# A change to a kernel

A Trainium2 kernel in raw Bass. Each change is traced through the code before it is run; then its result is given, and at the end why.

## The inputs

From the reference program:

~~~python
D_MODEL = 1024
BATCH = 1
SEQ = 256
DEPTH = 1
HEAD_DIM = 64
A_Q_HEADS = 8
A_KV_HEADS = 2
A_WINDOW = 128
B_GROUPS = ((128, 1), (512, 4), (2048, 16))
B_HEADS_PER_GROUP = 8
A_WIDTH = A_Q_HEADS * HEAD_DIM
B_WIDTH = B_HEADS_PER_GROUP * HEAD_DIM
N_BRANCHES = 2
N_BUCKETS = 32
MAX_DISTANCE = 1024
REL_HEADS = A_Q_HEADS + len(B_GROUPS) * B_HEADS_PER_GROUP
PROJ_SIZES = (A_WIDTH, A_KV_HEADS * HEAD_DIM, A_KV_HEADS * HEAD_DIM,
              len(B_GROUPS) * B_WIDTH, len(B_GROUPS) * B_WIDTH, len(B_GROUPS) * B_WIDTH,
              A_WIDTH, B_WIDTH, N_BRANCHES * D_MODEL)
IN_WIDTH = sum(PROJ_SIZES)
EPS = 1e-6
NEG_INF = -1e30
DEPTH_2 = 2
BRANCH_W = D_MODEL // 2
N_BRANCH = 3
NSA_HEADS = 8
NSA_GROUPS = 2
NSA_HPG = NSA_HEADS // NSA_GROUPS
NSA_DH = BRANCH_W // NSA_HEADS
NSA_KV = NSA_GROUPS * NSA_DH
CMP_BLOCK = 32
CMP_STRIDE = 16
CMP_HIDDEN = 2 * NSA_DH
SEL_BLOCK = 64
SEL_TOPK = 8
WINDOW = 512
Q_BLOCK = 128
RET_HEADS = 4
RET_DK = RET_DV // 2
def setup_inputs(seed=0):
    out = dict(first_inputs(seed))
    for name, value in second_inputs(seed + 1).items():
        if name != "x":
            out[name + "_2"] = value
    return out
def setup_inputs(seed=0):
    import zlib
    import numpy as np
    out = dict(_drawn_inputs(seed))
    spreads = {}
    factors = {'norm_gain': 8.0,
     'q_norm_a': 8.0,
     'k_norm_a': 8.0,
     'q_norm_b': 8.0,
     'k_norm_b': 8.0,
     'sink_a': 8.0,
     'b_merge': 8.0,
     'cmp_pe_k_2': 29.328,
     'ret_gn_2': 23.12,
     'conv_b_2': 162.706,
     'conv_ln_b_2': 51.696,
     'rel_table_2': 8.0,
     'norm_mix_2': 8.0,
     'cmp_w1_k_2': 8.0,
     'cmp_w2_k_2': 8.0,
     'cmp_pe_v_2': 8.0,
     'cmp_w1_v_2': 8.0,
     'cmp_w2_v_2': 8.0,
     'conv_w_2': 5.464,
     'conv_ln_g_2': 50.353,
     'norm_mlp_2': 8.0}
    for name, (base, spread) in spreads.items():
        noise = np.random.default_rng([zlib.crc32(name.encode()), seed]).standard_normal(out[name].shape)
        drawn = base * np.exp(spread * noise) if base else spread * noise
        out[name] = jnp.asarray(drawn.astype(out[name].dtype))
    for name, factor in factors.items():
        out[name] = (out[name] * factor).astype(out[name].dtype)
    return out
~~~

## The kernel

This version passes the check below. Parts that the changes do not touch are left out, as marked.

~~~python
from contextlib import ExitStack
import numpy as np
import concourse.bass as bass
from concourse import mybir
F32 = mybir.dt.float32
F32R = mybir.dt.float32r
ALU = mybir.AluOpType
ACT = mybir.ActivationFunctionType
AX = mybir.AxisListType
P = 128
TOKENS, D = 256, 1024
NB = TOKENS // P
KC = D // P
HD = 64
H = 8
HALF = 4 * 512
PAIRS = [0, 4, 1, 5, 2, 6, 3, 7]
SLOTS = 6
HI_SLOTS = 3
# ... lines 20 to 27 left out
TOEP = 3 * P
RUN = 2 * P
A_ROW, B_ROW = 2 * 3 * RUN, 2 * 5 * RUN
ROW = A_ROW + B_ROW + 512
# ... lines 32 to 41 left out
NORMED = ["qa", "kava", "qb0", "qb1", "qb2", "kb0", "kb1", "kb2"]
# ... lines 43 to 45 left out
FIRST_WIDE = ["ga", "gb", "mg0", "mg1", "mg2", "mg3"]
# ... lines 47 to 59 left out
FIRST_HALVES = halves_of(FIRST_PANELS, ())
# ... lines 61 to 63 left out
def transposed(name):
    return [f"{name}{b}" for b in range(NB)]
def by_columns(name):
    return [f"{name}{b}{i}" for i in range(2) for b in range(NB)]
def units_first():
    return [("A", h, 1) for h in PAIRS] + [("B", h, 2) for h in range(H)]
# ... lines 70 to 85 left out
def make_plan(panels, steps, slots, extra):
    steps = list(steps)
    plan = {}
    for p in panels:
        for s in range(KC):
            at = []
            if s in slots and steps:
                step = steps.pop(0)
                if step:
                    at.append(step)
            plan[p, s] = at + [(e, 0) for e in extra.get((p, s), [])]
    assert not steps
    return plan
FIRST_PLAN = make_plan(FIRST_WIDE, pair_steps(units_first(), 0), range(KC), {("mg2", 3): ["yA"]})
# ... lines 100 to 107 left out
def plan_tiles(plan, units):
    out = []
    for steps in plan.values():
        for e, u, *g in steps:
            if e == "S":
                out += [score_tile(units[2 * u + i], g[0]) for i in range(2)]
            elif e == "T":
                out += [f"T{units[u][0]}{units[u][1]}{g}" for g in range(units[u][2])]
            elif e in ("R0", "R2"):
                out += [e, f"R{int(e[1]) + 1}"]
            elif e in ("rot", "oR", "cv", "cz", "y", "yA"):
                out += transposed(e)
# ... lines 120 to 128 stand in the diff
def last_half(name, p, halves):
    i = [h for h, _ in halves].index(name)
    return p.startswith("cmpH") or all(q != p for _, q in halves[i + 1:])
def used_before(name, halves):
    i = [h for h, _ in halves].index(name)
# ... lines 134 to 136 left out
class Turns:
    def __init__(self, names, buffers, before=None):
        self.before = before or [0] * buffers
        self.at, count = {}, list(self.before)
        start = sum(self.before)
        for i, n in enumerate(names):
            b = (start + i) % buffers
            self.at[n] = (b, count[b])
            count[b] += 1
        self.after = count
        self.each = [c - b for c, b in zip(count, self.before)]
class Part:
    def __init__(self, tiles, panels, halves, high, names, l):
        self.turns = dict(tile=tiles, panel=panels, half=halves, high=high)
        self.halves = names
        self.l = l
    def turn(self, kind, name):
        t = self.turns[kind]
        b, before = t.at[name]
        return b, before if self.l is None else self.l * t.each[b] + before
# ... lines 157 to 166 left out
def area_map(sizes):
    at, end = {}, 0
    for name, size in sizes:
        at[name] = (end, end + size)
        end += size
    return at, end
AREA_1, END_1 = area_map([
# ... lines 174 to 178 left out
BUCKETS = 32
# ... lines 180 to 184 left out
def within(name, skip, size):
    at = AREA_2[name][0] + skip
# ... lines 187 to 198 left out
LOW_OF_BRANCH = (AREA_2["yc"], AREA_2["brT_lo"], within("L", 0, 1024))
# ... lines 200 to 204 left out
AREA = max(END_1, END_2)
def block_kernel(nc, a, out):
    ctx = ExitStack()
    with ctx:
        def sb(name, *shape):
            return ctx.enter_context(nc.sbuf_tensor(name, [P, *shape], F32))
        def sem(name):
            return ctx.enter_context(nc.semaphore(name))
# ... lines 213 to 216 left out
        ring, ring_lo = both_types("ring", SLOTS + HI_SLOTS, HALF)
        hT_hi = ctx.enter_context(nc.sbuf_tensor("hT_high", [P, KC, TOKENS], F32R))
        hT_lo = ctx.enter_context(nc.sbuf_tensor("hT_low", [P, KC, TOKENS], F32R))
# ... lines 220 to 229 left out
        area, area_r = both_types("area", AREA)
# ... lines 231 to 237 left out
        def head_bias(kind, head, odd):
            at, n = (0, 3) if kind == "A" else (A_ROW, 5)
# ... lines 240 to 245 left out
        def one(name):
            if name == "sga":
                return decay[:, :, :].rearrange("p h t -> p (h t)")
            s, e = AREA_1[name]
            return area[:, s:e]
# ... lines 251 to 253 left out
        def parts(name, at, n):
            s = name[0] + at
            return area_r[:, s:s + n]
# ... lines 257 to 278 left out
        low = stat[:, 223:224]
        rstd_sq = st(232, 2)
        rstd_half = st(234, 2)
        ident_loaded = sem("identity_loaded")
# ... lines 283 to 291 stand in the diff
        par_loaded = sem("layer_parameters_loaded")
        bmerge_loaded = sem("merge_bias_loaded")
        gain_loaded = sem("norm_gain_loaded")
        x_high = sem("operand_high_part_ready")
        En_loaded = sem("layer_bias_loaded")
        E_loaded = [sem(f"head_bias{i}_loaded") for i in range(2)]
        E_used = sem("head_bias_used")
        half_loaded = [sem(f"half{i}_loaded") for i in range(SLOTS)]
        half_used = sem("half_used")
        high_ready = sem("high_part_ready")
# ... lines 302 to 360 left out
        part_1 = Part(TILES_1, PANELS_1, HALVES_1, HIGH_1, FIRST_HALVES, None)
# ... lines 362 to 380 left out
        def width_of(name):
            return 4 * 280 if name.startswith("vsg") else 4 * 256 if name.startswith("kava") else HALF
        def places(part, n):
            if n < len(part.halves):
                name = part.halves[n][0]
                slot, before = part.turn("half", name)
                return name, slot, before, part.turns["high"].at[name][0]
            name = LAYER_HALVES[n - len(part.halves)][0]
            slot, before = HALVES_2.at[name]
            if part.l is not None:
                before = part.l * HALVES_2.each[slot] + (HALVES_2.each[slot] + before)
            return name, slot, before, HIGH_2.at[name][0]
        def past_end(part, n):
            return part.l == LAYERS - 1 and n >= len(part.halves)
        def round_half(act, part, n):
            if past_end(part, n):
                return
            name, slot, before, hi = places(part, n)
            if n >= HI_SLOTS:
# ... lines 400 to 408 stand in the diff
        def round_after(act, part, *used):
            for half in used:
                round_half(act, part, index_of(part, half) + HI_SLOTS)
        def low_half(g, part, n):
            if past_end(part, n):
                return
# ... lines 415 to 423 stand in the diff
            g.wait_ge(high_ready, count(part, len(FIRST_HALVES), N_HALVES, n + 1))
            g.tensor_tensor(ring_lo[:, slot, 0:w], ring[:, slot, 0:w], ring_lo[:, SLOTS + hi, 0:w], ALU.subtract).then_inc(low_ready, 1)
        def next_ready(part, i, b):
            return (0 if part.l is None else 4 * (part.l + 1)) + 2 * i + b + 1
        def sorted_columns(t, i, b):
            return t[:, 4 * i:4 * i + 4, :].rearrange("p k (i b s) -> p k b i s", b=NB, s=2)[:, :, b]
        def first_branch_parts(t):
            if t == 0:
                return (parts(AREA_1["qaT"], 0, 1024).rearrange("p (c t) -> p c t", c=4),
                        decay_r[:, :, :])
            return [parts(AREA_1["qbT"], 1024 * i, 1024).rearrange("p (c t) -> p c t", c=4) for i in range(2)]
        def branch_parts(i):
            return [parts(at, skip, 1024).rearrange("p (c t) -> p c t", c=4)
                    for at, skip in ((AREA_2["brT"], 1024 * i), (LOW_OF_BRANCH[i], 0))]
        def hidden_parts():
            return [parts(AREA_2["ffT"], 8192 * i, 8192).rearrange("p (k t) -> p k t", k=32) for i in range(2)]
# ... lines 440 to 443 left out
        def tile_sem(part, name):
            return tile_evicted[part.turn("tile", name)[0]]
        def panel_sem(part, name):
            return panel_evicted[part.turn("panel", name)[0]]
# ... lines 448 to 458 left out
        def normed_out(v, part, i):
# ... lines 460 to 487 left out
            v.sem_inc(y_ready, 1)
# ... lines 489 to 514 left out
                v.drain()
                for b in range(NB):
                    to = heads_of_group(y[:, b, :], i)
                    e = v.tensor_tensor(to, to, heads_of_group(yc[:, b, :], i), ALU.add)
                e.then_inc(y_ready, 1)
# ... lines 520 to 531 stand in the diff
                if i >= SLOTS:
                    wait_used(sp, part, part.halves[i - SLOTS][0])
                w = width_of(name)
                sp.dma_start(ring[:, slot, 0:w], source[:, 0:w]).then_inc(half_loaded[slot], 16)
            def load_first(i):
                name = FIRST_HALVES[i][0]
                load_half(part_1, name, a["w_first"][i])
# ... lines 539 to 548 stand in the diff
                load_first(i)
            sp.wait_ge(rows_stored, 16 * 3)
            Es = one("E").rearrange("p (s j) -> p s j", s=2)
            def load_bias(n):
                if n >= 2:
                    sp.wait_ge(E_used, n - 1)
                if n < 4:
                    for i in range(2):
                        for odd in range(2):
                            sp.dma_start(Es[odd:P:2, n % 2, i * TOEP:(i + 1) * TOEP], head_bias("A", n + 4 * i, odd))\
                              .then_inc(E_loaded[n % 2], 16)
                else:
                    for odd in range(2):
                        sp.dma_start(Es[odd:P:2, n % 2, 0:5 * P], head_bias("B", n - 4, odd)).then_inc(E_loaded[n % 2], 16)
            names = [h for h, _ in FIRST_HALVES]
# ... lines 564 to 567 left out
            sp.wait_ge(squares, NB)
            wait_done(sp, tile_done, part_1, "tile", "x11")
            sp.dma_start(x[:, :, :], a["x"].rearrange("(b p) d -> p b d", p=P)).then_inc(x_again, 16)
            used_at = {}
            for slot, steps in enumerate(FIRST_PLAN.values()):
# ... lines 573 to 585 left out
            sp.wait_ge(group_done, 4)
            sp.dma_start(two("En").rearrange("p (h j) -> p h j", h=H), toeplitz()).then_inc(En_loaded, 16)
            sp.dma_start(two("gain"), a["gains"][0].partition_broadcast(P)).then_inc(gain_loaded, 16)
            wait_done(sp, panel_done, part_1, "panel", "br01")
            sp.dma_start(decay[:, :, :], a["decay"]).then_inc(decay_loaded, 16)
            for i in range(SLOTS):
                name = LAYER_HALVES[i][0]
                slot = HALVES_2.at[name][0]
                wait_used(sp, part_1, FIRST_HALVES[len(FIRST_HALVES) - SLOTS + i][0])
                sp.dma_start(ring[:, slot, :], a["w_layers"][i]).then_inc(half_loaded[slot], 16)
            for l in range(LAYERS):
                part = layer(l)
                for i, (name, p) in enumerate(LAYER_HALVES):
                    if i >= SLOTS:
                        load_half(part, name, a["w_layers"][l * N_HALVES + i])
                    if name == "down0/6":
                        sp.wait_ge(squared, l * 8 + 8)
                        sp.dma_start(two("gain"), a["gains"][l + 1].partition_broadcast(P)).then_inc(gain_loaded, 16)
# ... lines 604 to 606 left out
                sp.wait_ge(panel_done[b], before + 1)
                sp.dma_start(par[:, :], a["par"][l + 1]).then_inc(par_loaded, 16)
                for i in range(SLOTS):
                    name = LAYER_HALVES[i][0]
                    slot = HALVES_2.at[name][0]
                    wait_used(sp, part, LAYER_HALVES[len(LAYER_HALVES) - SLOTS + i][0])
                    sp.dma_start(ring[:, slot, :], a["w_layers"][l * N_HALVES + (N_HALVES + i)]).then_inc(half_loaded[slot], 16)
            for b in range(NB):
                sp.wait_ge(result_ready, b + 1)
                sp.dma_start(out.rearrange("(b p) d -> b p d", p=P)[b], tok[:, b, :]).then_inc(stored, 16)
            sp.wait_ge(stored, 32)
            sp.wait_ge(par_loaded, 16 * LAYERS)
            for s in range(SLOTS):
                sp.wait_ge(half_loaded[s], 16 * (HALVES_2.after[s] + (LAYERS - 1) * HALVES_2.each[s]))
        @block.tensor
        def _(pe):
# ... lines 623 to 650 left out
            def rows_out(part, name, of, halves, width=512, plan=None, step=None, ready=None, after={}):
                ps, done = panel_for(part, name)
                for i, half in enumerate(halves):
                    if ready:
                        ready(i)
                    hi, lo = (w[:, 0:4 * width].rearrange("p (k n) -> p k n", k=4) for w in wait_parts(part, half))
# ... lines 657 to 672 left out
            def columns_out(part, name):
                ps, done = panel_for(part, name)
                for i in range(2):
                    hi, lo = (w.rearrange("p (k n) -> p k n", k=KC) for w in wait_parts(part, f"{name}/{i}"))
# ... lines 677 to 683 left out
            def columns_out_by_chunks(part, name, before_last, after):
                ps, done = panel_for(part, name)
                for group in range(2):
                    if group:
                        before_last()
                    for i in range(2):
                        hi, lo = (w.rearrange("p (k n) -> p k n", k=KC) for w in wait_parts(part, f"{name}/{i}"))
# ... lines 691 to 700 left out
            def turn(part, name, source, n=4, rows=P):
                ps, done = tile_for(part, name)
                for i in range(n):
                    mm = pe.transpose(ps[0:rows, i * P:(i + 1) * P], source(i), ident[:, :])
                mm.then_inc(done, 1)
            def turn_columns(part, name, rows, i, ready, base):
                pe.wait_ge(ready, base + (i + 1))
                for b in range(NB):
                    turn(part, f"{name}{b}{i}", lambda c: rows[:, b, (4 * i + c) * P:(4 * i + c + 1) * P])
# ... lines 710 to 712 left out
            def project_merged(part, branch, of, last_chunk, base):
                rows_out(part, branch, of, [f"{branch}/0"], after={2: lambda: turn_columns(part, "m", tok, 0, merged, base)})
# ... lines 715 to 717 left out
            def turn_next(part, i, b):
                pe.wait_ge(h_ready, next_ready(part, i, b))
                turn(part, f"n{b}{i}", lambda c: tok[:, b, (4 * i + c) * P:(4 * i + c + 1) * P])
            def turn_next_at(part, i, at):
                return {at + b: lambda b=b: turn_next(part, i, b) for b in range(NB)}
# ... lines 723 to 727 left out
            two_halves = lambda n: [f"{n}/0", f"{n}/1"]
            part = part_1
            onehot = parts(AREA_1["onehot"], 0, ROW)[0:2 * BUCKETS + 1, :].rearrange("p (t j) -> p t j", t=9)
            tabs = parts(AREA_1["tabs_parts"], 0, 40)[0:2 * BUCKETS + 1, :]
# ... lines 732 to 738 stand in the diff
                def product(k, of, w, first=False, last=False):
                    for b in range(NB):
                        mm = pe.matmul(ps[:, b, :], of[:, k, b * P:(b + 1) * P], w[:, k % 4, :], start=first, stop=last)
                    return mm
                for i in range(2):
                    ks = range(4 * i, 4 * i + 4)
                    low, high = (ring_lo[:, s, :].rearrange("p (k n) -> p k n", k=4)
                                 for s in (part.turn("half", f"qa/{i}")[0], SLOTS + part.turn("high", f"qa/{i}")[0]))
                    pe.wait_ge(x_high, 2 * i + NB)
                    if i == 0:
                        pe.wait_ge(first_high, 1)
                    else:
# ... lines 751 to 760 stand in the diff
                    if i == 0:
                        pe.wait_ge(first_low, 1)
                    else:
                        pe.wait_ge(low_ready, 2)
                    for k in ks:
                        if k == 2:
                            pe.wait_ge(low_ready, 1)
# ... lines 768 to 776 stand in the diff
                pe.matmul(ps[0:H, :], tabs[:, t * H:(t + 1) * H], onehot[:, i, :], start=True, stop=True).then_inc(done, 1)
            staged = tok[:, :, :].rearrange("p b (s n) -> p b s n", s=2)
            def turn_heads(n):
                p = NORMED[n]
                for b in range(NB):
                    pe.wait_ge(head_normed, NB * n + b + 1)
                    turn(part, f"{p}{b}", lambda c: staged[:, b, n % 2, c * P:(c + 1) * P], n=1 if p == "kava" else 4)
            for n, p in enumerate(FIRST_PANELS[:11]):
                between = {k: lambda i=i: head_bias_row(i) for (q, k), i in BIAS_AT.items() if q == p}
                if p == "qb0":
                    between[5] = lambda: turn_heads(0)
                if p == "qa":
                    first_panel()
                else:
                    rows_out(part, p, of_h, two_halves(p), 256 if p == "kava" else 512, after=between)
                if 2 <= n <= len(NORMED):
                    turn_heads(n - 1)
            qaT, kaT = one("qaT").rearrange("p (c t) -> p c t", c=4), one("kaT")
            qbT = one("qbT").rearrange("p (g c t) -> p g c t", g=3, c=4)
            kbT = one("kbT").rearrange("p (g c t) -> p g c t", g=3, c=4)
            va = one("va").rearrange("p (b n) -> p b n", b=2)
            vb = one("vb").rearrange("p (g b n) -> p g b n", g=3, b=2)
            def head_rows(h):
                s = HD * (h // 4)
                return slice(s, s + HD), h % 4
# ... lines 802 to 824 left out
            def open_group(u, base):
                if u % GROUP == 0 and (base is not None or u):
                    pe.wait_ge(group_evicted, u // GROUP if base is None else base + u // GROUP)
# ... lines 828 to 880 left out
            for l in range(LAYERS):
# ... lines 882 to 903 left out
                def compress(i):
                    name, half = (("cmpHk", "w1k"), ("cmpHv", "w1v"))[i]
# ... lines 906 to 965 left out
                def step_layer(e, u, g=0):
                    kind, h, _ = units[u]
# ... lines 968 to 1053 left out
                def turn_last(b):
                    pe.wait_ge(z_ready, l * NB + b + 1)
                    turn(part, f"z{b}1", lambda c: x[:, b, (4 + c) * P:(5 + c) * P])
# ... lines 1057 to 1066 left out
        def _(act):
            def row_squares(b, n):
                return act.activation(tok[:, b, :], x[:, b, :], ACT.Square, accum_out=ss[:, b:b + 1]).then_inc(squares, 1)
            def evict_next(part, i, b):
                ps = tile_of(act, part, f"n{b}{i}")
                act.activation(hT_hi[:, 4 * i:4 * i + 4, b * P:(b + 1) * P], ps[:, :].rearrange("p (c t) -> p c t", c=4),
                               ACT.Copy).then_inc(x_high, 1)
            def finish_next(part):
                for b in range(NB):
                    act.wait_ge(h_ready, next_ready(part, 1, b))
                    if b:
                        act.wait_ge(squares, 2 + 4 * (0 if part.l is None else part.l + 1) + b)
                    act.activation(two("sq")[:, 0:D], x[:, b, :], ACT.Square, accum_out=ss[:, b:b + 1]).then_inc(squares, 1)
# ... lines 1080 to 1089 stand in the diff
            def evict_x(i, b):
                ps = tile_of(act, part, f"x{b}{i}")
                for c in range(4):
# ... lines 1093 to 1110 stand in the diff
            rows_b = rows[:, A_ROW:A_ROW + B_ROW].rearrange("p (s g j) -> p g s j", s=2, g=5)
            def evict_bias_row(t):
                ps = tile_of(act, part, f"bias{t}")
                if t == 8:
                    to, of = rows[:, A_ROW + B_ROW:ROW], ps[0:H, :]
                else:
                    to = rows_a[:, t] if t < 3 else rows_b[:, t - 3]
                    of = ps[0:H, :].rearrange("p (s j) -> p s j", s=2)
                act.activation(to, of, ACT.Copy).then_inc(tile_sem(part, f"bias{t}"), 1)
            def store_bias_rows():
                for last_tile, s, e in ((2, 0, A_ROW), (7, A_ROW, A_ROW + B_ROW), (8, A_ROW + B_ROW, ROW)):
                    for t in range(last_tile - 2, last_tile + 1):
                        b, before = part.turn("tile", f"bias{t}")
                        act.wait_ge(tile_evicted[b], before + 1)
                    act.dma_start(bias_rows[:, s:e], rows[:, s:e]).then_inc(rows_stored, 16)
            squares_of = one("L").rearrange("p (b n) -> p b n", b=4)
            gain = dict(qa=0, kava=1, qb0=2, qb1=2, qb2=2, kb0=3, kb1=3, kb2=3)
            def evict_heads(n):
                p = NORMED[n]
# ... lines 1130 to 1162 left out
            def step_first(e, u, g=0):
# ... lines 1164 to 1170 left out
                elif e == "T":
                    PT = one("PT").rearrange("p (s g j) -> p s g j", s=2, g=2)[:, u % 2]
                    if u >= 2:
                        wait_products(act, part, u - 2)
                    for g in range(n):
                        ps = tile_of(act, part, f"T{kind}{h}{g}")
                        act.activation(PT[:, g, :], ps[:, :], ACT.Copy).then_inc(tile_sem(part, f"T{kind}{h}{g}"), 1)
                elif e == "V" and u + 2 < len(units):
                    exp_first(u + 2)
            for n, p in enumerate(FIRST_PANELS[:17]):
                for s in range(KC):
                    if s == 4:
                        round_after(act, part, f"{p}/0")
                    elif s == 6 and p == "qb0":
                        evict_heads(0)
                    if (p, s) in BIAS_AT:
                        evict_bias_row(BIAS_AT[p, s])
                    for e in FIRST_PLAN.get((p, s), []):
                        step_first(*e)
# ... lines 1190 to 1197 stand in the diff
                        if n >= 1:
                            act.wait_ge(head_sum, NB * (n - 1) + b + 1)
                        act.activation(squares_of[:, b, 0:w], ps[:, b, 0:w], ACT.Square, scale=rstd[:, b:b + 1]).then_inc(head_sq, 1)
                elif p in ("vb0", "vb1", "vb2"):
                    g = int(p[2])
                    to = one("vb").rearrange("p (g b n) -> p g b n", g=3, b=2)
                    for b in range(NB):
                        act.activation(to[:, g, b, :], ps[:, b, :], ACT.Identity, scale=rstd[:, b:b + 1]).then_inc(panel_sem(part, p), 1)
                elif p in ("ga", "gb"):
                    to = one("mgt").rearrange("p (c b n) -> p c b n", c=4, b=2)[:, :, 1, :]
                    for b in range(NB):
                        act.activation(to[:, b + 2 * (p == "gb"), :], ps[:, b, :], ACT.Tanh, scale=rstd_half[:, b:b + 1]).then_inc(gate_tanh, 1)
                else:
                    c = int(p[2])
                    to = one("mgt").rearrange("p (c b n) -> p c b n", c=4, b=2)
                    src = tok[:, :, :].rearrange("p b (s n) -> p b s n", s=2)
                    if c == 0:
                        bg, before = part.turn("panel", "gb")
                        act.wait_ge(panel_evicted[bg], before * 2 + 2)
                    for b in range(NB):
# ... lines 1218 to 1224 stand in the diff
            def evict_merged(part, i):
                for b in range(NB):
                    ps = tile_of(act, part, f"m{b}{i}")
                    if part.l is None:
                        to, of = sorted_columns(hT_hi, i, b), ps[:, :].rearrange("p (c i s) -> p c i s", c=4, s=2)
                    else:
                        to, of = hT_hi[:, 4 * i:4 * i + 4, b * P:(b + 1) * P], ps[:, :].rearrange("p (c t) -> p c t", c=4)
                    act.activation(to, of, ACT.Copy, scale=0.5).then_inc(merged_high, 1)
            round_after(act, part, "br00/0", "br01/0", "br10/0")
            evict_merged(part, 0)
            round_after(act, part, "br11/0")
            evict_merged(part, 1)
            round_after(act, part, "wo0/0", "wo0/1", "wo1/0")
# ... lines 1238 to 1240 left out
            round_after(act, part, "wo1/1")
            for l in range(LAYERS):
                part = layer(l)
                tz = two("tz").rearrange("p (b n) -> p b n", b=2)
                round_after(act, part, "gr/0")
# ... lines 1246 to 1270 left out
                def step_layer(e, u, g=0):
                    kind, h, _ = units[u]
# ... lines 1273 to 1276 left out
                    elif e == "T":
# ... lines 1278 to 1281 left out
                        act.activation(PT, ps[:, 0:3 * P], ACT.Copy).then_inc(tile_sem(part, f"T{kind}{h}0"), 1)
# ... lines 1283 to 1313 left out
                    elif e == "PcT":
                        ps = tile_of(act, part, "PcT")
                        act.activation(two("PcT"), ps[:, :], ACT.Copy).then_inc(tile_sem(part, "PcT"), 1)
                    elif e == "y":
                        for b in range(NB):
                            ps = tile_of(act, part, f"y{b}")
                            act.activation(branch_parts(0)[0][:, :, b * P:(b + 1) * P], ps[:, :].rearrange("p (c t) -> p c t", c=4),
                                           ACT.Copy, scale=0.5).then_inc(y_high, 1)
# ... lines 1322 to 1370 left out
                for i in range(FF_PANELS):
                    round_after(act, part, f"ff{i}/0")
                    act.wait_ge(squares_full, l * 8 + (i + 1))
                    act.activation(hidden_parts()[0][:, 4 * i:4 * i + 4, :], sq[:, i % 2, :].rearrange("p (k t) -> p k t", k=4),
                                   ACT.Copy).then_inc(squares_high, 1)
# ... lines 1376 to 1388 left out
        def _(v):
            part = part_1
            v.memset(one("tabs")[2 * BUCKETS:2 * BUCKETS + 1, :], 1.0).then_inc(pad_ready, 1)
# ... lines 1392 to 1400 left out
            def bias_table_parts():
                whole, split = one("tabs"), parts(AREA_1["tabs_parts"], 0, 40)
                first_copy, second_copy, mask = slice(0, BUCKETS), slice(BUCKETS, 2 * BUCKETS), slice(2 * BUCKETS, 2 * BUCKETS + 1)
                v.wait_ge(table_loaded, 16 * 4)
                v.tensor_copy(split[first_copy, :], whole[first_copy, :]).then_inc(table_parts, 1)
                v.tensor_copy(split[mask, :], whole[mask, :]).then_inc(table_parts, 1)
                v.tensor_copy(split[second_copy, :], whole[second_copy, :])
                v.drain()
                v.tensor_tensor(split[second_copy, :], whole[second_copy, :], split[second_copy, :], ALU.subtract).then_inc(table_parts, 1)
            lows = [0]
            def lows_to(part, half):
                until = index_of(part, half) + HI_SLOTS + 1
                for n in range(lows[0], until):
                    low_half(v, part, n)
                lows[0] = until
# ... lines 1416 to 1426 left out
            def outputs_low(part, name, to, scale, base):
                for b in range(NB):
                    ps = tile_of(v, part, f"{name}{b}")
                    v.wait_ge(y_high, base + (b + 1))
                    bs = slice(b * P, (b + 1) * P)
                    v.scalar_tensor_tensor(to[1][:, :, bs], ps[:, :].rearrange("p (c t) -> p c t", c=4), scale,
                                           to[0][:, :, bs], ALU.mult, ALU.subtract).then_inc(tile_sem(part, f"{name}{b}"), 1)
            def low_tile(part, name, i, b, scale):
                ps = tile_of(v, part, f"{name}{b}{i}")
                ks, bs = slice(4 * i, 4 * i + 4), slice(b * P, (b + 1) * P)
                if part.l is None:
                    lo, of, hi = sorted_columns(hT_lo, i, b), ps[:, :].rearrange("p (c i s) -> p c i s", c=4, s=2), sorted_columns(hT_hi, i, b)
                else:
                    lo, of, hi = hT_lo[:, ks, bs], ps[:, :].rearrange("p (c t) -> p c t", c=4), hT_hi[:, ks, bs]
                v.scalar_tensor_tensor(lo, of, scale, hi, ALU.mult, ALU.subtract).then_inc(tile_sem(part, f"{name}{b}{i}"), 1)
# ... lines 1442 to 1445 left out
            def first_low_tile(i, b):
                v.wait_ge(x_high, 2 * i + b + 1)
                ps = tile_of(v, part, f"x{b}{i}")
                bs = slice(b * P, (b + 1) * P)
                for c in range(4):
                    k = 4 * i + c
# ... lines 1452 to 1469 stand in the diff
            squares_of = one("L").rearrange("p (b n) -> p b n", b=4)
            staged = tok[:, :, :].rearrange("p b (s n) -> p b s n", s=2)
            units = units_first()
            Es = one("E").rearrange("p (s j) -> p s j", s=2)
            def bias_of(u):
                return u // 2 if u < H else u - 4
            def logits_group(u, g):
                kind, h, n = units[u]
                L = one("L").rearrange("p (s b j) -> p s b j", s=2, b=2)[:, u % 2]
# ... lines 1479 to 1486 left out
                for b in range(NB):
                    init = first[:, 12 + h:13 + h] if kind == "A" else low
                    if g == 0:
                        at = backwards(P * (1 - b), TOKENS, end=TOEP * (1 + (u % 2 if kind == "A" else 0)))
                    else:
                        at = backwards(0, TOKENS, end=5 * P)
# ... lines 1493 to 1503 left out
                if kind == "B" or u % 2 == 1:
                    v.sem_inc(E_used, 1)
# ... lines 1506 to 1514 left out
            for n, p in enumerate(FIRST_PANELS[:17]):
                for s in range(KC):
                    if s == 2 and n >= 1:
                        lows_to(part, f"{FIRST_PANELS[n - 1]}/1")
                    elif s == 6:
# ... lines 1520 to 1525 stand in the diff
                        v.wait_ge(head_sq, NB * n + b + 1)
                        if n >= 1:
# ... lines 1528 to 1535 stand in the diff
                        if n >= 2:
                            tile_of(v, part, f"{NORMED[n - 2]}{b}")
                        e = v.scalar_tensor_tensor(staged[:, b, n % 2, 0:nh * HD].rearrange("p (h d) -> p h d", d=HD),
                                                   ps[:, b, 0:nh * HD].rearrange("p (h d) -> p h d", d=HD), rstd[:, b:b + 1],
                                                   hr[:, b, 0:nh].unsqueeze(2).broadcast_to([P, nh, HD]), ALU.mult, ALU.mult)
                        e.then_inc(head_normed, 1)
                        if p == "kava":
                            va = one("va").rearrange("p (b n) -> p b n", b=2)
                            v.tensor_scalar(va[:, b, :], ps[:, b, P:2 * P], rstd[:, b:b + 1], None, ALU.mult)\
                             .then_inc(panel_sem(part, p), 1)
                    if p != "kava":
                        for b in range(NB):
                            v.wait_ge(head_normed, NB * n + b + 1)
                            v.sem_inc(panel_sem(part, p), 1)
                elif p in ("ga", "gb"):
                    ps = panel_of(v, part, p)
                    i = int(p == "gb")
                    t = one("mgt").rearrange("p (c b n) -> p c b n", c=4, b=2)[:, :, 1, :]
                    to = one("sga" if p == "ga" else "sgb").rearrange("p (b n) -> p b n", b=2)
# ... lines 1555 to 1558 left out
                elif p.startswith("mg"):
# ... lines 1560 to 1572 left out
                    for b in range(NB):
                        v.wait_ge(merge_sum, NB * c + b + 1)
                        v.sem_inc(panel_sem(part, p), 1)
            def merge(part, branches, mgt, base, last_branch=None):
                for i in range(branches):
                    for c in range(2):
                        ps = panel_of(v, part, f"br{i}{c}")
                        cs = slice(c * 512, (c + 1) * 512)
# ... lines 1581 to 1599 left out
            def add_columns(part, name, c, scale=None, split=False, ready=None):
                ps = panel_of(v, part, name)
                cs = slice(c * 512, (c + 1) * 512)
                for b in range(NB):
                    if scale is None:
                        v.tensor_tensor(x[:, b, cs], x[:, b, cs], ps[:, b, :], ALU.add).then_inc(panel_sem(part, name), 1)
# ... lines 1606 to 1614 left out
            def gain_columns(part, c, b):
                cs = slice(c * 512, (c + 1) * 512)
                v.tensor_tensor(tok[:, b, cs], x[:, b, cs], two("gain")[:, cs], ALU.mult).then_inc(h_ready, 1)
# ... lines 1618 to 1625 left out
            def next_columns(part, name, c, scale=None):
                add_columns(part, name, c, scale, split=c == 1)
                if c == 0:
                    v.wait_ge(gain_loaded, 16 * (1 if part.l is None else part.l + 2))
# ... lines 1630 to 1652 left out
            for l in range(LAYERS):
# ... lines 1654 to 1752 left out
                def logits_layer(u):
                    kind, h, _ = units[u]
                    mx = mxs[u % 2]
                    L = two("L").rearrange("p (s j) -> p s j", s=2)[:, u % 2]
                    if u >= 2:
                        k2, h2, _ = units[u - 2]
                        tile_of(v, part, f"T{k2}{h2}0")
                        v.sem_inc(taken, 1)
# ... lines 1761 to 1763 left out
                    v.sem_inc(taken, 1)
# ... lines 1765 to 1858 left out
                def step_layer(e, u, g=0):
# ... lines 1860 to 1862 left out
                    elif e in ("T", "V"):
# ... lines 1864 to 1867 left out
                        if j == TAPS - 1:
                            v.sem_inc(conv_ready, 1)
# ... lines 1870 to 1887 left out
                    elif e == "oR":
                        for b in range(NB):
                            ps = tile_of(v, part, f"oR{b}")
                            hi, lo = branch_parts(1)
# ... lines 1892 to 1901 left out
                    elif e == "cv":
# ... lines 1903 to 1910 left out
                        for b in range(NB):
                            v.tensor_scalar(staged[:, b, 1, :], pss[b][:, :], cna[:, b, 0:1], crs[:, b:b + 1], ALU.subtract, ALU.mult)
                            v.drain().then_inc(tile_sem(part, f"cv{b}"), 1)
                            v.sem_inc(conv_normed, 1)
# ... lines 1915 to 1929 left out
                def conv_branch():
# ... lines 1931 to 1933 left out
                    hi, lo = parts(AREA_2["brT"], 2048, 1024), parts(LOW_OF_BRANCH[2], 0, 1024)
                    v.tensor_copy(hi, two("z"))
                    v.drain()
                    v.tensor_tensor(lo, two("z"), hi, ALU.subtract).then_inc(branch_ready, 1)
# ... lines 1938 to 1956 left out
                hi, lo = hidden_parts()
# ... lines 1958 to 1977 left out
                for i in range(FF_PANELS - 1):
                    lows_to(part, f"down0/{i}")
                update = next_columns if l < LAYERS - 1 else add_columns
                update(part, "down0", 0, rstd_sq)
                for i in (FF_PANELS - 1, FF_PANELS, FF_PANELS + 1):
                    lows_to(part, f"down{i // FF_PANELS}/{i % FF_PANELS}")
                if l < LAYERS - 1:
                    next_low(part, 0)
                for i in range(2, FF_PANELS - 1):
                    lows_to(part, f"down1/{i}")
# ... lines 1988 to 1990 left out
                lows_to(part, f"down1/{FF_PANELS - 1}")
# ... lines 1992 to 1996 left out
        @block.gpsimd
        def _(g):
            def inverse_root(to, of, scale, out_sem, shape_power):
                g.sem_inc(taken, 1)
# ... lines 2001 to 2008 stand in the diff
            g.wait_ge(rstd_root, 1)
            g.tensor_scalar(rstd_half, rstd, 0.5, None, ALU.mult).then_inc(rstd_ready, 1)
            for n, p in enumerate(NORMED):
                nh = 2 if p == "kava" else 8
# ... lines 2013 to 2067 left out
def rope_table():
    half = HD // 2
# ... lines 2070 to 2083 left out
def pack(inputs):
# ... lines 2085 to 2094 left out
    for c in range(2):
        cs = slice(512 * c, 512 * c + 512)
# ... lines 2097 to 2099 left out
    w_first = np.stack([pad_half(halves[p][int(n.split("/")[1])]) for n, p in FIRST_HALVES])
    w_layers, par = [], []
    for l in range(LAYERS):
        w = f["w_in_2"][l]
        at = dict(kc=512, vc=640, ks=768, vs=896, kw=1024, vw=1152)
# ... lines 2105 to 2112 left out
        for c in range(2):
            cs = slice(512 * c, 512 * c + 512)
# ... lines 2115 to 2136 left out
    return dict(
        x=f["x"][0], w_first=w_first, w_layers=np.stack(w_layers), par=np.stack(par),
        first=np.concatenate([by_partition(f["norm_gain"][0]), gains, np.tile(f["sink_a"][0:1], (P, 1))], 1),
        rel_bias=f["rel_bias"], rel_table=f["rel_table_2"], b_merge=f["b_merge"][0].reshape(-1),
# ... lines 2141 to 2155 left out
~~~

## The check

Each version is built for the chip and then run in the instruction-level simulator with its race detector on. The run must end, and the outputs must be finite and agree with the reference within bounds. A version can fail by a data race, a semaphore race, a deadlock, NaN or inf, wrong values, a read of memory that it has not written, or a refusal by the build. The simulator fills memory that was never written with NaN and refuses most reads of bytes that still belong to an earlier tile.

## Change 1, to the kernel above

~~~diff
--- before.py
+++ after.py
@@ -120,9 +120,9 @@
             elif e not in ("V", "ro0", "ro1"):
                 out.append(e)
     return out
-BIAS_AT = {("kava", 6): 0, ("kava", 7): 1, **{("qb0", k): k + 2 for k in range(5)}, ("qb0", 6): 7, ("qb0", 7): 8}
-FIRST_TILES = (by_columns("x") + [f"bias{i}" for i in range(7)] + transposed("qa") + ["bias7", "bias8"]
-               + [t for p in NORMED[1:] for t in transposed(p)] + plan_tiles(FIRST_PLAN, units_first())
+BIAS_AT = {**{("qb0", k): k - 2 for k in (2, 3, 4)}, ("qb0", 6): 3, ("qb0", 7): 4, **{("qb1", k): k + 5 for k in range(4)}}
+FIRST_TILES = (by_columns("x") + [f"bias{i}" for i in range(3)] + transposed("qa") + [f"bias{i}" for i in range(3, 5)]
+               + transposed("kava") + [f"bias{i}" for i in range(5, 9)] + [t for p in NORMED[2:] for t in transposed(p)] + plan_tiles(FIRST_PLAN, units_first())
                + transposed("yB") + by_columns("m") + by_columns("n"))
 LAYER_TILES = (["rs"] + plan_tiles(LAYER_PLAN, units_layer())
                + by_columns("m") + by_columns("z") + by_columns("n"))
@@ -283,9 +283,11 @@
         first_loaded = sem("first_gains_loaded")
         table_loaded = sem("bias_tables_loaded")
         onehot_loaded = sem("bucket_rows_loaded")
+        onehot_rounded = sem("bucket_rows_rounded")
         table_parts = sem("bias_table_parts_ready")
         rope_loaded = sem("rotation_loaded")
-        x_loaded = [[sem(f"columns{i}_of_x{b}_loaded") for b in range(NB)] for i in range(2)]
+        x_loaded = [sem(f"x{b}_loaded") for b in range(NB)]
+        first_half_loaded = sem("first_chunks_of_weights_loaded")
         x_again = sem("x_in_natural_order_loaded")
         first_high = sem("high_part_of_first_chunks_ready")
         first_low = sem("low_part_of_first_chunks_ready")
@@ -400,9 +402,6 @@
                 wait_used(act, part, part.halves[n - HI_SLOTS][0])
             act.wait_ge(half_loaded[slot], before * 16 + 16)
             w = width_of(name)
-            if part.l is None and n == 0:
-                act.activation(ring_lo[:, SLOTS + hi, w // 2:w], ring[:, slot, w // 2:w], ACT.Copy).then_inc(high_ready, 1)
-                return
             act.activation(ring_lo[:, SLOTS + hi, 0:w], ring[:, slot, 0:w], ACT.Copy).then_inc(high_ready, 1)
         def index_of(part, half):
             return [h for h, _ in part.halves].index(half)
@@ -415,9 +414,10 @@
             name, slot, _, hi = places(part, n)
             w = width_of(name)
             if part.l is None and n == 0:
+                g.wait_ge(first_high, 1)
                 g.tensor_tensor(ring_lo[:, slot, 0:w // 2], ring[:, slot, 0:w // 2], ring_lo[:, SLOTS + hi, 0:w // 2], ALU.subtract)\
                  .then_inc(first_low, 1)
-                g.wait_ge(high_ready, 1)
+                g.wait_ge(first_high, 2)
                 g.tensor_tensor(ring_lo[:, slot, w // 2:w], ring[:, slot, w // 2:w], ring_lo[:, SLOTS + hi, w // 2:w], ALU.subtract)\
                  .then_inc(low_ready, 1)
                 return
@@ -520,12 +520,9 @@
         @block.sync
         def _(sp):
             sorted_x = a["x"].rearrange("(i b s) d -> b i s d", b=NB, s=2)
-            def load_x(i):
-                for b in range(NB):
-                    cs = slice(i * 512, (i + 1) * 512)
-                    sp.dma_start(x[:, b, cs], sorted_x[b][:, :, cs]).then_inc(x_loaded[i][b], 16)
             sp.dma_start(first[:, :], a["first"]).then_inc(first_loaded, 16)
-            load_x(0)
+            sp.dma_start(x[:, 0, :], sorted_x[0]).then_inc(x_loaded[0], 16)
+            sp.dma_start(x[:, 1, :], sorted_x[1]).then_inc(x_loaded[1], 16)
             def load_half(part, name, source):
                 i = [h for h, _ in part.halves].index(name)
                 slot = part.turn("half", name)[0]
@@ -539,10 +536,18 @@
                 if name == "mg0/0":
                     sp.dma_start(one("mgt").rearrange("p (c b n) -> p c b n", c=4, b=2)[:, :, 0, :],
                                  a["b_merge"].rearrange("(c n) -> c n", c=4).partition_broadcast(P)).then_inc(bmerge_loaded, 16)
-            load_first(0)
-            load_x(1)
-            for i in range(1, SLOTS):
+            slot = part_1.turn("half", "qa/0")[0]
+            sp.dma_start(ring[:, slot, 0:HALF // 2], a["w_first"][0][:, 0:HALF // 2]).then_inc(first_half_loaded, 16)
+            sp.dma_start(ring[:, slot, HALF // 2:HALF], a["w_first"][0][:, HALF // 2:HALF]).then_inc(half_loaded[slot], 16)
+            for i in range(1, 4):
                 load_first(i)
+            sp.dma_start(one("onehot")[0:2 * BUCKETS + 1, :], a["onehot"]).then_inc(onehot_loaded, 16)
+            for i in range(4, SLOTS):
+                load_first(i)
+            for copy in range(2):
+                tabs = one("tabs")[BUCKETS * copy:BUCKETS * (copy + 1), :]
+                sp.dma_start(tabs[:, 0:32], a["rel_bias"]).then_inc(table_loaded, 16)
+                sp.dma_start(tabs[:, 32:40], a["rel_table"]).then_inc(table_loaded, 16)
             sp.dma_start(rope[:, :, :, :], a["rope"]).then_inc(rope_loaded, 16)
             sp.dma_start(par[:, :], a["par"][0]).then_inc(par_loaded, 16)
             for i in range(SLOTS, 20):
@@ -732,7 +737,7 @@
             pe.wait_ge(ident_loaded, 16)
             def turn_x(i):
                 for b in range(NB):
-                    pe.wait_ge(x_loaded[i][b], 16)
+                    pe.wait_ge(x_loaded[b], 16)
                     turn(part, f"x{b}{i}", lambda c: x[:, b, (4 * i + c) * P:(4 * i + c + 1) * P])
             def first_panel():
                 ps, done = panel_for(part, "qa")
@@ -751,10 +756,8 @@
                         pe.wait_ge(high_ready, 2)
                     for k in ks:
                         if k == 2:
-                            pe.wait_ge(high_ready, 1)
+                            pe.wait_ge(first_high, 2)
                         product(k, hT_hi, high, first=k == 0)
-                    if i == 0:
-                        turn_x(1)
                     columns_ready(part, "x", i)
                     for k in ks:
                         product(k, hT_lo, high)
@@ -768,9 +771,10 @@
                         mm = product(k, hT_hi, low, last=k == KC - 1)
                     mm.then_inc(half_used if i == 0 else done, 1)
             turn_x(0)
+            turn_x(1)
             def head_bias_row(i):
                 if i == 0:
-                    pe.wait_ge(onehot_loaded, 16)
+                    pe.wait_ge(onehot_rounded, 2)
                     pe.wait_ge(table_parts, 3)
                 t = (0, 0, 0, 1, 1, 1, 2, 3, 4)[i]
                 ps, done = tile_for(part, f"bias{i}")
@@ -1080,10 +1084,6 @@
                     evict_next(part, 1, b)
             part = part_1
             act.dma_start(ident[:, :], a["ident"]).then_inc(ident_loaded, 16)
-            for copy in range(2):
-                tabs = one("tabs")[BUCKETS * copy:BUCKETS * (copy + 1), :]
-                act.dma_start(tabs[:, 0:32], a["rel_bias"]).then_inc(table_loaded, 16)
-                act.dma_start(tabs[:, 32:40], a["rel_table"]).then_inc(table_loaded, 16)
             act.wait_ge(pad_ready, PADS)
             act.activation(brs[:, 0, 0:1], zero, ACT.Identity)
             act.wait_ge(first_loaded, 16)
@@ -1093,18 +1093,20 @@
                     k = 4 * i + c
                     e = act.activation(hT_hi[:, k, b * P:(b + 1) * P], ps[:, c * P:(c + 1) * P], ACT.Identity, scale=first[:, k:k + 1])
                 e.then_inc(x_high, 1)
+            act.sem_inc(high_ready, 1)
+            for i in range(2):
+                for b in range(NB):
+                    evict_x(i, b)
+            for n in range(1, HI_SLOTS):
+                round_half(act, part, n)
             for b in range(NB):
-                evict_x(0, b)
-            round_half(act, part, 0)
-            for b in range(NB):
-                evict_x(1, b)
-            round_half(act, part, 1)
-            for b in range(NB):
+                act.wait_ge(x_loaded[b], 16)
+                row_squares(b, b)
+            def round_bucket_rows():
+                act.wait_ge(onehot_loaded, 16)
                 for i in range(2):
-                    act.wait_ge(x_loaded[i][b], 16)
-                row_squares(b, b)
-            for n in range(2, HI_SLOTS):
-                round_half(act, part, n)
+                    of = slice(AREA_1["onehot"][0] + i * ROW // 2, AREA_1["onehot"][0] + (i + 1) * ROW // 2)
+                    act.activation(area_r[0:2 * BUCKETS + 1, of], area[0:2 * BUCKETS + 1, of], ACT.Copy).then_inc(onehot_rounded, 1)
             start = AREA_1["L"][0] + 1024
             rows = area[0:H, start:start + ROW]
             rows_a = rows[:, 0:A_ROW].rearrange("p (s g j) -> p g s j", s=2, g=3)
@@ -1190,8 +1192,10 @@
                 ps = panel_of(act, part, p)
                 if n == 0:
                     act.wait_ge(rstd_ready, 1)
-                elif n == 2:
+                elif n == 3:
                     store_bias_rows()
+                if n == 0:
+                    round_after(act, part, "qa/1")
                 if n < len(NORMED):
                     for b in range(NB):
                         w = P if p == "kava" else 512
@@ -1218,7 +1222,10 @@
                         act.wait_ge(merge_sum, NB * c + NB)
                         act.activation(to[:, c, b, :], src[:, b, c % 2, :], ACT.Tanh, scale=0.5)\
                            .then_inc(merge_tanh, 1)
-                round_after(act, part, f"{p}/1")
+                if n == 0:
+                    round_bucket_rows()
+                else:
+                    round_after(act, part, f"{p}/1")
                 if 2 <= n <= len(NORMED):
                     evict_heads(n - 1)
             evict_outputs(1)
@@ -1452,18 +1459,19 @@
                     e = v.scalar_tensor_tensor(hT_lo[:, k, bs], ps[:, c * P:(c + 1) * P], first[:, k:k + 1], hT_hi[:, k, bs],
                                                ALU.mult, ALU.subtract)
                 e.then_inc(tile_sem(part, f"x{b}{i}"), 1)
+            name, slot, _, hi = places(part, 0)
+            def first_rounded(i):
+                at = slice(i * HALF // 2, (i + 1) * HALF // 2)
+                v.wait_ge(half_loaded[slot] if i else first_half_loaded, 16)
+                v.tensor_copy(ring_lo[:, SLOTS + hi, at], ring[:, slot, at]).then_inc(first_high, 1)
             first_low_tile(0, 0)
-            name, slot, before, hi = places(part, 0)
-            v.wait_ge(half_loaded[slot], 16)
-            v.tensor_copy(ring_lo[:, SLOTS + hi, 0:HALF // 2], ring[:, slot, 0:HALF // 2])
-            v.drain().then_inc(first_high, 1)
+            for i in range(2):
+                first_rounded(i)
             first_low_tile(0, 1)
             low_half(v, part, 0)
             for b in range(NB):
                 first_low_tile(1, b)
-            low_half(v, part, 1)
-            bias_table_parts()
-            for n in range(2, HI_SLOTS):
+            for n in range(1, HI_SLOTS):
                 low_half(v, part, n)
             v.wait_ge(rstd_ready, 1)
             lows[0] = HI_SLOTS
@@ -1520,6 +1528,10 @@
                         lows_to(part, f"{p}/0")
                     for e in FIRST_PLAN.get((p, s), []):
                         step_first(*e)
+                if n == 0:
+                    lows_to(part, "qa/1")
+                elif n == 1:
+                    bias_table_parts()
                 if n < len(NORMED):
                     nh = 2 if p == "kava" else 8
                     for b in range(NB):
@@ -1528,8 +1540,6 @@
                             v.wait_ge(head_rstd, n)
                         v.tensor_reduce(hs[:, b, 0:nh], squares_of[:, b, 0:nh * HD].rearrange("p (h d) -> p h d", d=HD),
                                         AX.X, ALU.add).then_inc(head_sum, 1)
-                    if n == 0:
-                        lows_to(part, "qa/1")
                     ps = panel_of(v, part, p)
                     v.wait_ge(head_rstd, n + 1)
                     for b in range(NB):
@@ -2001,8 +2011,6 @@
                 g.tensor_scalar(to, of, scale, EPS, ALU.mult, ALU.add)
                 g.drain()
                 g.tensor_tensor(to, to, shape_power, ALU.pow).then_inc(out_sem, 1)
-            g.wait_ge(half_loaded[0], 16)
-            g.dma_start(parts(AREA_1["onehot"], 0, ROW)[0:2 * BUCKETS + 1, :], a["onehot"]).then_inc(onehot_loaded, 16)
             g.wait_ge(pad_ready, PADS)
             g.wait_ge(squares, 2)
             inverse_root(rstd, ss, 1.0 / D, rstd_root, half_power[:, 0:2])
~~~

### Trace

1. Hunks, in order.
 - `BIAS_AT`/`FIRST_TILES`: bias tiles move from kava/qb0 to qb0/qb1.
 - Semaphores: `onehot_rounded` and `first_half_loaded` are new; `x_loaded` becomes one per b.
 - `round_half`: the n==0 branch is gone. `low_half` n==0 now waits on `first_high` 1, then 2.
 - SP: whole-row x loads, half 0 in two DMAs, and onehot and tabs loads moved here.
 - PE: x waits, `first_high` 2, both `turn_x` calls up front, `onehot_rounded` 2 before bias0.
 - ACT: tabs DMAs gone, `sem_inc(high_ready)`, four x evictions, rounding of halves 1 and 2, squares, `round_bucket_rows`, later `store_bias_rows`, earlier `round_after("qa/1")`.
 - DVE: `first_rounded`, earlier `lows_to("qa/1")`, later `bias_table_parts`.
 - Pool: onehot DMA gone.

2. Tile order. The list is x00,x10,x01,x11, bias0-2, qa0-1, bias3-4, kava0-1, bias5-8, qb0... On PE, qb0 runs k=2,3,4 -> bias0,1,2, k=5 -> `turn_heads(0)`, k=6,7 -> bias3,4. After the panel comes `turn_heads(1)` (kava), then qb1 k=0..3 -> 5..8, then `turn_heads(2)`. This is the list's order. ACT does bias2 at s=4, `evict_heads(0)` at s=6 before bias3, `evict_heads(1)` at the end of n=2, and bias5-8 in n=3. Nine bias tiles remain, so later tile turns keep their numbers.

3. Half 0 bytes. The first DMA fills columns 0..1023 (k=0,1) and signals `first_half_loaded`; the second fills 1024..2047 and signals `half_loaded[slot]`. DVE waits on the matching one: `v.wait_ge(half_loaded[slot] if i else first_half_loaded, 16)`. Does a later wait see too small a count? The next tenant of slot 0 is half 6 with before=1, so the wait is 32: 16 from the second DMA and 16 from its own. The count is kept.

4. Half 0, high and low. `ring_lo` is the other-typed view of `ring`, so the low part overwrites its source. `low_half` runs on DVE after `g.wait_ge(first_high, 1)`, then 2. Each is incremented by the completing copy, which also closes the same-engine read-after-write that the Trainium skill's VectorE page says the DRAIN alone does not cover. PE waits for `first_high` 1 before k=0, 2 at k==2, then `first_low` 1 and `low_ready` 1. All values are reached.

5. `high_ready`. `act.sem_inc(high_ready, 1)` replaces half 0's increment. Could some wait of 1 now pass too early? Both printed waits of 1 became `first_high` 2. PE's wait of 2 for qa/1 needs the sem_inc plus the completed rounding of half 1, and `low_half(1)` waits on n+1=2. Only ACT increments it, so no early pass is found.

6. X path. x[:, b, :] comes whole on `x_loaded[b]`, and PE waits 16 before each transpose. ACT evicts x00,x10,x01,x11, giving `x_high` 1..4, while DVE waits 1,2,3,4. That also keeps ACT and DVE off the same tile bank together. Could up-front `turn_x(1)` stall for ever when tiles are few? It needs x00 evicted by DVE, and that eviction waits on no PE product but x00's own transposes. There is no cycle. `x_again` waits for `squares` NB and x11 done, so the overwrite of x follows every read.

7. ACT n=0. At s=4 `round_after("qa/0")` rounds half 3. Then `round_after("qa/1")` rounds half 4 into the high slot of half 1: its `wait_used` follows PE's use of qa/1, and PE had waited `low_ready` 2, so `low_half(1)` had read that slot. The end of n=0 calls `round_bucket_rows()` in place of a second call, so half 4 is rounded once. DVE's `lows_to("qa/1")` now precedes the `head_sum` reduce and waits for `high_ready` 5. ACT gives that before its squares, needing only panel qa done and half 4 loaded. It closes.

8. Onehot. The old Pool DMA cast into F32R; now SP copies into the plain `one("onehot")` view, and the Trainium skill's DMA page confines casts to GpSimd. The source is fed from `a["onehot"]`, whose packing is left out; the previous float32r destination was a cast in any case, and the other inputs are float32. ACT then rounds columns 0..2303 and 2304..4607 of partitions 0..64 in place, element onto itself, after `onehot_loaded` 16. ROW = 1536+2560+512 = 4608 = 9*512, so two halves cover all nine tiles. PE waits `onehot_rounded` 2.

9. Tables. SP fills partitions 0..63 of tabs with four DMAs, 64 in total; DVE waits `16 * 4` at n==1. Partition 64 is memset by DVE itself and disjoint. PE needs `table_parts` 3 only at qb0 k=2. DVE reaches that point after kava's s loop, which needs high parts 5 and below, rounded by ACT at kava s=4. PE's qb0 panel does not gate it.

10. Bias rows live longer. rows start at L+1024, and squares of qb0 (w=512) now fall between bias0-4 and the store. Do they overlap? `squares_of` is L split by b=4, and the L size is left out; stride 512 puts b=0,1 at 0..1023, ending exactly at rows. With a larger stride the earlier version would have written squares under its own unfinished row-store DMA, since no printed wait on `rows_stored` stands on ACT there. Stride 512 fits both. Areas beyond L are left out. Of the writes that can now fall inside the lifetime, `va`, written at n=1, already came after the first rows in the earlier version, which had bias0 and bias1 at kava. qaT writes already fell inside the old lifetime, and kaT writes came right behind the unfinished store.

11. Store and readers. `store_bias_rows` at n==3 follows bias8 at qb1 s=3 and waits on each tile's `tile_evicted`. SP waits `rows_stored` 48 after loading halves up to 19, which need half 13 (kb1) used. ACT's n=3 needs halves up to about 10. No cycle, and mgt and E loads still come after that wait.

12. Removed waits. Pool loses `half_loaded[0]` 16, which guarded only the onehot timing. Pool's next waits are `pad_ready` and `squares` 2, supplied by DVE/ACT without Pool. The ACT squares still write tok before `rstd_ready`, which DVE waits on before staging into tok.

13. Weighing. The riskiest new access is the in-place rounding of onehot read by PE, closed by `pe.wait_ge(onehot_rounded, 2)`. Next are the bias rows kept across qb0's squares, where the layout is only inferred. No counter, order or slot fault turned up, so the forecast is that the version passes.

Verdict before the run: it passes the check (chance of passing: 80 in 100).

### Result

The version passed the check.

## Why change 1 passed

A near version failed with a semaphore race:

~~~text
SemaphoreRace: Activation (I-7819) increments semaphore 128:high_part_ready from 1 to 2 and is not ordered after DVE (I-9114)'s wait for it >= 1, which can be met by DVE (I-9104) (incremented it to 1) and also by this update: on hardware the wait may pass after either.
~~~

From that version to this one:

~~~diff
--- before.py
+++ after.py
@@ -418,5 +418,5 @@
                 g.tensor_tensor(ring_lo[:, slot, 0:w // 2], ring[:, slot, 0:w // 2], ring_lo[:, SLOTS + hi, 0:w // 2], ALU.subtract)\
                  .then_inc(first_low, 1)
-                g.wait_ge(high_ready, 1)
+                g.wait_ge(first_high, 2)
                 g.tensor_tensor(ring_lo[:, slot, w // 2:w], ring[:, slot, w // 2:w], ring_lo[:, SLOTS + hi, w // 2:w], ALU.subtract)\
                  .then_inc(low_ready, 1)
@@ -757,5 +757,5 @@
                     for k in ks:
                         if k == 2:
-                            pe.wait_ge(high_ready, 1)
+                            pe.wait_ge(first_high, 2)
                         product(k, hT_hi, high, first=k == 0)
                     columns_ready(part, "x", i)
@@ -1094,4 +1094,5 @@
                     e = act.activation(hT_hi[:, k, b * P:(b + 1) * P], ps[:, c * P:(c + 1) * P], ACT.Identity, scale=first[:, k:k + 1])
                 e.then_inc(x_high, 1)
+            act.sem_inc(high_ready, 1)
             for i in range(2):
                 for b in range(NB):
@@ -1463,5 +1464,5 @@
                 at = slice(i * HALF // 2, (i + 1) * HALF // 2)
                 v.wait_ge(half_loaded[slot] if i else first_half_loaded, 16)
-                v.tensor_copy(ring_lo[:, SLOTS + hi, at], ring[:, slot, at]).then_inc(high_ready if i else first_high, 1)
+                v.tensor_copy(ring_lo[:, SLOTS + hi, at], ring[:, slot, at]).then_inc(first_high, 1)
             first_low_tile(0, 0)
             for i in range(2):
~~~

The easiest place to break is the count of `high_ready`. The second part of half 0 is now rounded by DVE, while half 1 is rounded by ACT, and no printed line orders those two against each other.

The near version put DVE's copy on `high_ready` (`high_ready if i else first_high`) and kept the two waits for `high_ready` 1, in `low_half` and on PE at `k == 2`. Its message names DVE taking the count to 1, ACT taking it from 1 to 2, and a DVE wait for 1 that either increment could meet. The DVE wait is likely the one in `low_half`. PE's wait had the same two possible sources, though the message does not name it. Passing on ACT's increment, PE could read rounded bytes of `ring_lo` not yet written (not run). On DVE, `first_low_tile(0, 1)` stands between the copy and its reader.

Here both copies signal `.then_inc(first_high, 1)` and both readers wait for `first_high` 2. Only DVE raises `first_high`, so 2 means both copies are complete. `act.sem_inc(high_ready, 1)` supplies the count once given for half 0. Half 1 therefore still brings `high_ready` to 2, every later wait keeps its number, and ACT alone raises it.

The deciding rule, that a wait must not be satisfiable by an uncounted increment that is ordered neither after the wait nor after the increments the wait counted, lies behind the message.

On a chip. No chip run of this version is shown, and a pass in the simulator leaves that open.

The trace in hindsight. The forecast was right. Step 5 decided it, with step 4: `first_high` reaches 2 only through DVE, and `high_ready` is raised by ACT alone.

Step 7 is false in "needing only panel qa done and half 4 loaded". Before `round_after(act, part, "qa/1")`, ACT also passes `act.wait_ge(rstd_ready, 1)`. Pool raises `rstd_ready` after `squares` 2, which ACT signals earlier, so no cycle follows.

Step 10 rested on the unprinted size of L and inferred a stride of 512. Step 8 took the packing of `a["onehot"]` on trust. In the simulator, the pass settles the doubts about the longer-lived bias rows, the in-place rounding and the early `turn_x(1)`. Step 13 named the onehot rounding as riskiest; the near run failed on `high_ready`.

To carry over. When part of a rounding job moves to another engine, list who increments each counting semaphore: a wait for 1 is unsafe if a second engine can also supply it with an increment ordered neither after the wait nor after the increment the wait counts. Give the moved part its own semaphore, and check that the old count is still made up for later waits.
